# A change to a kernel

A Trainium2 kernel in Tile. Each change is traced through the code before it is run; then its result is given, and at the end why.

## The inputs

From the reference program:

~~~python
D_MODEL = 1024
BATCH = 1
SEQ = 256
DEPTH = 2
HEAD_DIM = 64
A_HEADS = 4
A_CONFIGS = ((128, 1), (512, 4), (2048, 16))
B_HEADS = 4
B_KV_HEADS = 2
B_WINDOW = 128
ROPE_THETA = 150000.0
C_HEADS = 8
C_KV_HEADS = 2
CMP_BLOCK = 32
CMP_STRIDE = 16
CMP_HIDDEN = 256
SEL_BLOCK = 64
SEL_TOPK = 16
C_WINDOW = 512
BLOCK = 128
REL_BUCKETS = 32
REL_MAX_DIST = 2048
D_FF = 4 * D_MODEL
MIX_WIDTH = (A_HEADS + B_HEADS + C_HEADS) * HEAD_DIM
DN_ALPHA = (2 * DEPTH) ** 0.25
DN_BETA = (8 * DEPTH) ** -0.25
LN_EPS = 1e-5
NEG = -1e30
FORCE = 1e4
IN_WIDTHS = (
    A_HEADS * HEAD_DIM, A_HEADS * HEAD_DIM, A_HEADS * HEAD_DIM,
    B_HEADS * HEAD_DIM, B_KV_HEADS * HEAD_DIM, B_KV_HEADS * HEAD_DIM,
    C_HEADS * HEAD_DIM,
    C_KV_HEADS * HEAD_DIM, C_KV_HEADS * HEAD_DIM,
    C_KV_HEADS * HEAD_DIM, C_KV_HEADS * HEAD_DIM,
    C_KV_HEADS * HEAD_DIM, C_KV_HEADS * HEAD_DIM,
    C_HEADS * 3,
)
N_IN = sum(IN_WIDTHS)
_drawn_inputs = setup_inputs
def setup_inputs(seed: int = 0) -> dict:
    key = jax.random.key(seed)
    ks = jax.random.split(key, 16)
    f32 = jnp.float32
    nrm = lambda k, shape, s: jax.random.normal(k, shape, f32) * s
    return {
        "x": nrm(ks[0], (BATCH, SEQ, D_MODEL), 1.0),
        "c": nrm(ks[1], (BATCH, D_MODEL), 1.0),
        "positions": jnp.broadcast_to(jnp.arange(SEQ, dtype=jnp.int32), (BATCH, SEQ)),
        "w_in": nrm(ks[2], (DEPTH, D_MODEL, N_IN), D_MODEL ** -0.5),
        "w_out": nrm(ks[3], (DEPTH, MIX_WIDTH, D_MODEL), DN_BETA * MIX_WIDTH ** -0.5),
        "rel_bias": nrm(ks[4], (REL_BUCKETS, A_HEADS + C_HEADS), 0.2),
        "sinks": nrm(ks[5], (DEPTH, B_HEADS), 1.0),
        "cmp_pos": nrm(ks[6], (DEPTH, 2, CMP_BLOCK, HEAD_DIM), 0.1),
        "cmp_w1": nrm(ks[7], (DEPTH, 2, CMP_BLOCK * HEAD_DIM, CMP_HIDDEN), (CMP_BLOCK * HEAD_DIM) ** -0.5),
        "cmp_w2": nrm(ks[8], (DEPTH, 2, CMP_HIDDEN, HEAD_DIM), CMP_HIDDEN ** -0.5),
        "mlp_w1": nrm(ks[9], (DEPTH, D_MODEL, D_FF), D_MODEL ** -0.5),
        "mlp_w2": nrm(ks[10], (DEPTH, D_FF, D_MODEL), DN_BETA * D_FF ** -0.5),
        "ada_w": nrm(ks[11], (DEPTH, D_MODEL, 6 * D_MODEL), 0.1 * D_MODEL ** -0.5),
        "ada_b": nrm(ks[12], (DEPTH, 6 * D_MODEL), 0.01),
        "ln_g": 1.0 + nrm(ks[13], (DEPTH, 2, D_MODEL), 0.02),
        "ln_b": nrm(ks[14], (DEPTH, 2, D_MODEL), 0.02),
    }
def setup_inputs(seed=0):
    import zlib
    import numpy as np
    out = dict(_drawn_inputs(seed))
    spreads = {}
    factors = {'rel_bias': 4.184, 'sinks': 8.0, 'cmp_pos': 5.082, 'ada_b': 4.644}
    for name, (base, spread) in spreads.items():
        noise = np.random.default_rng([zlib.crc32(name.encode()), seed]).standard_normal(out[name].shape)
        drawn = base * np.exp(spread * noise) if base else spread * noise
        out[name] = __import__('jax').numpy.asarray(drawn.astype(out[name].dtype))
    for name, factor in factors.items():
        out[name] = (out[name] * factor).astype(out[name].dtype)
    return out
~~~

## The kernel

This version passes the check below. Parts that the changes do not touch are left out, as marked.

~~~python
import math
from contextlib import ExitStack
import numpy as np
import concourse.bass as bass
import concourse.tile as tile
from concourse import mybir
from concourse._compat import with_exitstack
F32 = mybir.dt.float32
F32R = mybir.dt.float32r
I32 = mybir.dt.int32
AF = mybir.ActivationFunctionType
OP = mybir.AluOpType
AX = mybir.AxisListType
PSUM = bass.MemoryType.PSUM
DRAM = bass.MemoryType.DRAM
S, D, DEPTH, FF, N_IN = 256, 1024, 2, 4096, 2584
KC = D // 128
NCMP = 15
BIG = 1e30
LN_EPS = 1e-5
RT2 = math.sqrt(2.0)
GELU_C = math.sqrt(2.0 / math.pi)
NTOE = 384
AT = (4, 2, 6, 4, 5, 5)
GROUPS = ((0, 4, 0), (4, 8, 32))
_c = lambda o, n=64: list(range(o, o + n))
T_TILES = (
    [_c(1792, 128), _c(1920, 128), _c(2048, 128), _c(2304, 128)]
# ... lines 29 to 32 left out
VC_COLS = _c(2176, 128) + _c(2432, 128) + _c(2560, 24)
VAB_COLS = _c(512, 256) + _c(1152, 128)
NVC, NVAB = len(VC_COLS), len(VAB_COLS)
_FIRST = [c for t in T_TILES[:10] for c in t] + VC_COLS
NFIRST = len(_FIRST)
_LATE = [("t10", 0, 8, T_TILES[10]), ("vab0", 0, 4, VAB_COLS), ("vab1", 4, 4, VAB_COLS),
         ("t11", 0, 8, T_TILES[11] + T_TILES[12]), ("t13", 0, 8, T_TILES[13] + T_TILES[14])]
CHUNKS = [[(f"k{k}", k, 1, _FIRST) for k in range(KC)] + _LATE,
          [("vc0", 0, 6, VC_COLS), ("vc1", 6, 2, VC_COLS)]
          + [(f"t{t}", 0, 8, T_TILES[t] + T_TILES[t + 1]) for t in (0, 2, 4, 6, 8)] + _LATE]
CHUNK_OFF = [{}, {}]
# ... lines 44 to 48 left out
W_IN_SIZE = _o
MIX_ROWS = ([r for g in range(4) for r in _c(512 + 64 * g) + _c(512 + 64 * (g + 4))]
            + [r for t in range(2) for r in _c(256 + 64 * t) + _c(256 + 64 * (t + 2))]
            + _c(0, 256))
ADA = {1: (1024, 1536, 0, 512), 2: (4096, 4608, 3072, 3584)}
GATE = {3: 2048, 4: 5120}
def _consts():
# ... lines 56 to 73 left out
    vmask = (i[:, None] // 16 == np.arange(8)[None, :]).astype(np.float32)
    return np.concatenate([ident, swap64, swap32, maskb, cmask, cval, frq, sgn, mhalf, sel, vmask], axis=1)
def _onehot():
    d = (NTOE - 1 - 127) - np.arange(NTOE) + 0
# ... lines 78 to 88 left out
    out[32, 0] = np.where(ok, a, BIG)
    return out
CO = dict(ident=0, swap64=128, swap32=256, maskb=384, cmask=640, cval=672, frq=704, sgn=705, mhalf=706, sel=707, vmask=739)
NCO = 747
# ... lines 93 to 97 left out
def trunk_kernel(ctx: ExitStack, tc: tile.TileContext, a):
    nc = tc.nc
    pool = lambda name, bufs=1, **k: ctx.enter_context(tc.tile_pool(name=name, bufs=bufs, **k))
    cst = pool("cst")
    big = pool("big")
    raw = pool("raw", 4)
    spl = pool("spl", 10)
    att = pool("att")
    sm = pool("sm", 3)
    ps = pool("ps", 2, space=PSUM)
    dr = pool("dr", space=DRAM)
    p1 = cst.tile([128, NP1], F32, name="p1")
    nc.sync.dma_start(p1, a["p1"])
    def rawload(src, n=2048):
        t = raw.tile([128, 2048], F32, name="raw", tag="raw")
        nc.sync.dma_start(t[:, :n], src)
        return t
    def flat(src, off, n):
        return bass.AP(tensor=src.tensor, offset=src.offset + off, ap=[[n, 128], [1, n]])
    co = cst.tile([128, NCO], F32, name="co")
    ident = co[:, 0:128]
    sw64, sw32 = co[:, 128:256], co[:, 256:384]
    cc = lambda k, n: co[:, CO[k]:CO[k] + n]
    p2 = cst.tile([128, NP2], F32, name="p2")
    pp = lambda k, o, n: p2[:, P2[k] + o:P2[k] + o + n]
    se = cst.tile([128, 3, KC], F32, name="se")
    cT = p1[:, 0:KC]
# ... lines 125 to 129 left out
    crep = cst.tile([128, KC, 32], F32, name="crep")
    nc.vector.tensor_copy(crep, se[:, 2][:, :, None].to_broadcast([128, KC, 32]))
    hT = big.tile([128, 2, KC, S], F32R, name="hT")
    ones = cst.tile([128, 32], F32, name="ones")
    nc.vector.memset(ones, 1.0)
    ROUND = {}
    def gemv_mm(gv, t, kc, j, cols, width, start, stop):
        nc.tensor.matmul(gv[32 * j:32 * j + 32, :width], crep[:, kc, :], t[:, cols:cols + width],
                         start=start, stop=stop, tile_position=(0, 32 * j), skip_group_check=True)
    def parts(t, n, eng=None):
        hi = spl.tile([128, 1024], F32R, name="whi", tag="w")[:, :n]
        lo = spl.tile([128, 1024], F32R, name="wlo", tag="w")[:, :n]
        nc.scalar.activation(hi, t, AF.Copy)
        (eng or nc.vector).tensor_tensor(lo, t, hi.bitcast(F32), op=OP.subtract)
        return hi, lo
    def split(t, rows, n):
        out = []
        for piece in pieces(t, rows, n, out):
            piece()
        return out
    def pieces(t, rows, n, out, step=None):
        step = step or 1024 // n
        def piece(i, k):
            def run(eng=None):
                hi, lo = parts(t[:, i * n:(i + k) * n], k * n, eng)
                out.extend((hi[:, j * n:(j + 1) * n], lo[:, j * n:(j + 1) * n]) for j in range(k))
            return run
        return [piece(i, min(step, rows - i)) for i in range(0, rows, step)]
    def gemv(l, r, dve=False, early=0):
        gate = r in GATE
        w = 256 if gate else 512
        nk = 2 if gate else 1
        if dve:
            acc = [att.tile([128, D], F32, name="qk", tag="qk", bufs=3) for _ in range(1 if gate else 2)]
        else:
            gv = ps.tile([128, 512], F32, name="gv", tag="pt")
        ahead = []
        for st in range(KC // nk):
            load = lambda i: rawload(a["adag"][l, r - 3, i] if gate else a["ada"][l, r - 1, i])
            if st == 0 and early:
                ahead += [load(i) for i in range(early)]
                yield
            t = ahead[st] if st < len(ahead) else load(st)
            for k in range(nk):
                kc = st * nk + k
                if dve:
                    for i, ac in enumerate(acc):
                        src = t[:, (k + i) * D:(k + i + 1) * D]
                        if kc == 0:
# ... lines 179 to 185 left out
        if dve:
            gv = ps.tile([128, 512], F32, name="gv", tag="pt")
            for j in range(4):
                nc.tensor.matmul(gv[32 * j:32 * j + 32, :w], ones,
                                 acc[j * w // D][:, j * w % D:j * w % D + w], start=True, stop=True,
                                 tile_position=(0, 32 * j), skip_group_check=True)
        rs = u2("rs")
        nc.scalar.activation(rs[:, :w], gv[:, :w], AF.Copy)
        if gate:
# ... lines 195 to 199 left out
            gd = dr.tile([4, 256], F32, name=f"gd{l}{r}")
            nc.sync.dma_start(gd, rs[0:128:32, :256])
            G = big.tile([128, D], F32, name="G")
            nc.sync.dma_start(G, bass.AP(tensor=gd.tensor, offset=gd.offset, ap=[[0, 128], [1, D]]))
            ROUND[l, r] = G
            return
        tp = ps.tile([128, 4, 128], F32, name="tp", tag="pt")
        for i in range(4):
            nc.tensor.transpose(tp[:, i, :], rs[:, i * 128:(i + 1) * 128], ident)
        md = sm.tile([128, 4, 4], F32, name="md")
        ab = {(0, 2): 0, (1, 1): 1, (1, 2): 2}[l, r]
        nc.vector.tensor_tensor(md, tp[:, :, 0:128:32],
                                pp("ab", 16 * ab, 16).rearrange("p (i j) -> p i j", i=4), op=OP.add)
        sb = sm.tile([128, 2, 4, 2], F32, name="sb", bufs=3)
# ... lines 214 to 220 left out
    def filler(k):
        for _ in range(k):
            while fill:
                try:
                    next(fill[0])
                    break
                except StopIteration:
                    fill.pop(0)
    def first_h(kc):
        gv = ps.tile([128, 512], F32, name="gv", tag="pt")
# ... lines 231 to 238 left out
        md = sm.tile([128, 2], F32, name="md0")
# ... lines 240 to 246 left out
        nc.scalar.activation(hT[:, 0, kc], h32, AF.Copy)
        nc.vector.tensor_tensor(hT[:, 1, kc], h32, hT[:, 0, kc].bitcast(F32), op=OP.subtract)
    def first_chunk(kc, prs, vs):
        off, _, n = CHUNK_OFF[0][f"k{kc}"]
# ... lines 251 to 264 left out
    def wchunk(l, name):
        off, nk, n = CHUNK_OFF[l][name]
        t = rawload(flat(a["w_in"][l], off, nk * n), nk * n)
        return split(t, nk, n)
    def t_pair(w, n=2):
        o = ps.tile([128, n, S], F32, name="mm", tag="mm")
        for i in range(n):
            c = slice(i * 128, (i + 1) * 128)
            for kc in range(KC):
                hi, lo = w[kc]
                nc.tensor.matmul(o[:, i], hi[:, c], hT[:, 0, kc], start=kc == 0, stop=False, skip_group_check=True)
                nc.tensor.matmul(o[:, i], hi[:, c], hT[:, 1, kc], start=False, stop=False, skip_group_check=True)
                nc.tensor.matmul(o[:, i], lo[:, c], hT[:, 0, kc], start=False, stop=kc == KC - 1,
                                 skip_group_check=True)
        return o
    def v_mm(o, b, kc, hi, lo):
        t = slice(b * 128, (b + 1) * 128)
        nc.tensor.matmul(o, hT[:, 0, kc, t], hi, start=kc == 0, stop=False)
        nc.tensor.matmul(o, hT[:, 0, kc, t], lo, start=False, stop=False)
        nc.tensor.matmul(o, hT[:, 1, kc, t], hi, start=False, stop=kc == KC - 1)
    def v_tile(ws, b, n):
        o = ps.tile([128, n], F32, name="mmv", tag="mm")
        t = slice(b * 128, (b + 1) * 128)
        for x_, w_ in ((0, 0), (1, 0), (0, 1)):
            for kc in range(KC):
                nc.tensor.matmul(o, hT[:, x_, kc, t], ws[kc][w_], start=kc == 0 and x_ + w_ == 0,
                                 stop=kc == KC - 1 and w_ == 1)
        return o
    class Norm:
        def __init__(self, b, halves, G, lnb):
            self.b, self.halves, self.G, self.lnb = b, halves, G, lnb
            self.r = new_P().rearrange("p g k -> p (g k)")
            self.st = sm.tile([128, 2, 6], F32, name="st")
        def half(self, h):
            self.times(h)
            self.sums(h)
            self.spread(h)
        def times(self, h):
            self.tmp = u2("tmp")
            nc.vector.tensor_tensor(self.tmp, self.halves[h], self.G[:, h * 512:(h + 1) * 512], op=OP.mult)
        def sums(self, h):
            s = slice(h * 512, (h + 1) * 512)
            nc.vector.scalar_tensor_tensor(self.r[:, s], x[:, self.b, s], RT2, self.tmp, op0=OP.mult, op1=OP.add)
        def spread(self, h):
            nc.vector.bn_stats(self.st[:, h], self.r[:, h * 512:(h + 1) * 512])
        def stats(self):
            mv = self.mv = sm.tile([128, 2], F32, name="mv")
            nc.vector.bn_aggr(mv, self.st)
            ve = self.ve = sm.tile([128, 3], F32, name="ve")
            nc.vector.tensor_scalar(ve[:, 0:1], mv[:, 1:2], LN_EPS, None, op0=OP.add)
            nc.gpsimd.tensor_tensor(ve[:, 1:2], ve[:, 0:1], cc("mhalf", 1), op=OP.pow)
        def scaled(self):
            r, mv, ve = self.r, self.mv, self.ve
            nc.vector.scalar_tensor_tensor(ve[:, 2:3], mv[:, 0:1], -1.0, ve[:, 1:2], op0=OP.mult, op1=OP.mult)
            nc.scalar.activation(r[:, 512:], r[:, 512:], AF.Identity, bias=ve[:, 2:3], scale=ve[:, 1:2])
            nc.vector.tensor_scalar(r[:, :512], r[:, :512], mv[:, 0:1], ve[:, 1:2], op0=OP.subtract, op1=OP.mult)
        def keep(self, eng):
            for h in range(2):
                s = slice(h * 512, (h + 1) * 512)
                eng.tensor_tensor(x[:, self.b, s], self.r[:, s], self.lnb[:, 0, s], op=OP.mult)
                eng.tensor_tensor(x[:, self.b, s], x[:, self.b, s], self.lnb[:, 1, s], op=OP.add)
        def store(self):
            for h in range(2):
                s = slice(h * 512, (h + 1) * 512)
                nc.sync.dma_start(a["out"][0, self.b * 128:(self.b + 1) * 128, s], x[:, self.b, s])
    def load_ln(l, s):
        t = big.tile([128, 2, D], F32, name="lnb", bufs=1)
        for i, k in enumerate(("ln_g", "ln_b")):
            src = a[k]
            nc.sync.dma_start(t[:, i], bass.AP(tensor=src.tensor, offset=src.offset + (2 * l + s) * D,
                                               ap=[[0, 128], [1, D]]))
        return t
    class MakeH:
        def __init__(self, b, r, sb):
            self.t, self.r, self.sb = slice(b * 128, (b + 1) * 128), r, sb
            self.h32, self.tp = [None, None], [None, None]
        def turn(self, jj):
            tp = self.tp[jj] = ps.tile([128, 4, 128], F32, name="tp", tag="pt")
            for i in range(4):
                nc.tensor.transpose(tp[:, i, :], self.r[:, (jj * 4 + i) * 128:(jj * 4 + i + 1) * 128], ident)
        def modulate(self, jj):
            tp, sb = self.tp[jj], self.sb
            h3 = self.h32[jj] = u2("h32").rearrange("p (k t) -> p k t", k=4)
            for i in range(4):
                s_, b_ = sb[:, 0, i, jj:jj + 1], sb[:, 1, i, jj:jj + 1]
                if jj:
                    nc.scalar.activation(h3[:, i], tp[:, i], AF.Identity, bias=b_, scale=s_)
                else:
                    nc.vector.tensor_scalar(h3[:, i], tp[:, i], s_, b_, op0=OP.mult, op1=OP.add)
        def high(self, jj):
            nc.scalar.activation(hT[:, 0, jj * 4:jj * 4 + 4, self.t], self.h32[jj], AF.Copy)
        def low(self, jj):
            ks = slice(jj * 4, jj * 4 + 4)
            return nc.vector.tensor_tensor(hT[:, 1, ks, self.t], self.h32[jj], hT[:, 0, ks, self.t].bitcast(F32),
                                    op=OP.subtract)
    def transition(products, accs, G, lnb, rnd, before, work):
        N = [Norm(b, accs[b], G, lnb) for b in range(2)]
        H = [MakeH(b, N[b].r, ROUND[rnd]) for b in range(2)]
        E = mybir.EngineType
        with tc.manual_schedule(engines={E.DVE, E.Activation, E.Pool}):
            before[0]()
            for h in range(2):
                products(0, (h,))
                N[0].half(h)
            N[0].stats()
            before[1](nc.gpsimd)
            before[2](nc.gpsimd)
            N[0].scaled()
            for jj in range(2):
                H[0].turn(jj)
            products(1, (0, 1))
            H[0].modulate(0)
            H[0].modulate(1)
            N[1].times(0)
            H[0].high(0)
            H[0].high(1)
            for p in before[3:]:
                p(nc.gpsimd)
            H[0].low(0)
            N[1].sums(0)
            H[0].low(1)
            N[1].spread(0)
            N[1].half(1)
            N[1].stats()
            work[0](0)
            N[1].scaled()
            work[1](0)
            for jj in range(2):
                H[1].turn(jj)
            H[1].modulate(0)
            H[1].modulate(1)
            H[1].high(0)
            H[1].high(1)
            H[1].low(0)
            end = H[1].low(1)
            for b in range(2):
                N[b].keep(nc.gpsimd)
            for w in work:
                w(1)
        return end.ins
    bias = cst.tile([128, 12, 256], F32, name="bias")
    cosT = cst.tile([128, S], F32, name="cosT")
    sinT = cst.tile([128, S], F32, name="sinT")
    flip = cst.tile([128, 128], F32, name="flip")
    def bias_rows():
        oh = new_P().rearrange("p g k -> p (g k)")[:33, :2 * NTOE].rearrange("p (g n) -> p g n", g=2)
        nc.sync.dma_start(oh, a["oh"])
        nc.sync.dma_start(flip, a["flip"])
        rb = cst.tile([33, 64], F32, name="rb")
        nc.vector.memset(rb, 1.0)
        for h0, n, c in GROUPS:
            nc.sync.dma_start(rb[0:32, c:c + n], a["rel_bias"][:, h0:h0 + n])
        o = ps.tile([128, 512], F32, name="bt", tag="pt")
        for g, (h0, n, c) in enumerate(GROUPS):
            nc.tensor.matmul(o[c:c + 32, :NTOE], rb[:, c:c + 32], oh[:, g, :], start=True, stop=True,
                             tile_position=(0, c), skip_group_check=True)
        v = u2("bv")[:64, :NTOE]
        nc.vector.tensor_copy(v, o[:64, :NTOE])
        out = []
        for g, (h0, n, c) in enumerate(GROUPS):
            d = dr.tile([8, NTOE], F32, name=f"bd{g}")
            nc.gpsimd.dma_start(d[:n], v[c:c + n])
            out.append(d)
        return out
    def bias_tables(bd):
        for g, h0, n in ((1, 4, 4), (1, 8, 4), (0, 0, 4)):
            d = bd[g]
            t = new_P().rearrange("p h k -> p (h k)")
            nc.gpsimd.dma_start(t.rearrange("p (h k) -> p h k", h=n),
                              bass.AP(tensor=d.tensor, offset=d.offset + (4 * NTOE if h0 == 8 else 0),
                                      ap=[[1, 128], [NTOE, n], [1, 256]]))
            for i in range(0, n, 2):
                o = ps.tile([128, 512], F32, name="bt", tag="pt")
                nc.tensor.matmul(o, flip, t[:, i * 256:(i + 2) * 256], start=True, stop=True)
                nc.vector.tensor_copy(bias[:, h0 + i:h0 + i + 2, :].rearrange("p h k -> p (h k)"), o)
                yield
    def rope_tables():
        pi32 = att.tile([128, S], I32, name="pi32", tag="pTc", bufs=2)
        src = a["positions"]
        nc.sync.dma_start(pi32, bass.AP(tensor=src.tensor, offset=src.offset, ap=[[0, 128], [1, S]]))
        t = new_P()
        an, k, f = t[:, 0], t[:, 1], t[:, 2]
        nc.vector.tensor_copy(an, pi32)
        nc.vector.tensor_scalar(an, an, cc("frq", 1), None, op0=OP.mult)
        magic = 1.5 * 2 ** 23
        nc.vector.tensor_scalar(k, an, 1.0 / (2 * math.pi), magic, op0=OP.mult, op1=OP.add)
        nc.vector.tensor_scalar(k, k, magic, None, op0=OP.subtract)
        c1 = 6.28125
        c2 = float(np.round((2 * math.pi - c1) * 2 ** 20) / 2 ** 20)
        c3 = 2 * math.pi - c1 - c2
        for c in (c1, c2, c3):
            nc.vector.scalar_tensor_tensor(an, k, -c, an, op0=OP.mult, op1=OP.add)
        nc.vector.scalar_tensor_tensor(f, an, -1.0, an, op0=OP.mult, op1=OP.max)
        nc.vector.tensor_scalar(f, f, -1.0, math.pi / 2, op0=OP.mult, op1=OP.add)
        nc.scalar.activation(cosT, f, AF.Sin)
        nc.vector.tensor_scalar(k, an, -1.0, math.pi, op0=OP.mult, op1=OP.add)
        nc.vector.tensor_tensor(f, an, k, op=OP.min)
        nc.vector.tensor_scalar(k, an, -1.0, -math.pi, op0=OP.mult, op1=OP.add)
        nc.vector.tensor_tensor(f, f, k, op=OP.max)
        nc.scalar.activation(sinT, f, AF.Sin)
        nc.vector.tensor_scalar(sinT, sinT, cc("sgn", 1), None, op0=OP.mult)
    def softmax_head(s, P, mask, init, negm, den):
        nc.vector.tensor_tensor_reduce(out=P, in0=s, in1=mask, scale=1.0, scalar=init,
                                       op0=OP.add, op1=OP.min, accum_out=negm)
        nc.scalar.activation(P, P, AF.Exp, bias=negm, scale=-1.0, accum_out=den)
    def scale_P(act, P, by):
        if act:
            nc.scalar.activation(P, P, AF.Copy, scale=by)
        else:
            nc.vector.tensor_scalar(P, P, by, None, op0=OP.mult)
    def transposed(P, kb):
        tp = ps.tile([128, 4, 128], F32, name="tp", tag="pt")
        for g in range(4):
            nc.tensor.transpose(tp[:, g, :], P[:, g, kb * 128:(kb + 1) * 128], ident)
        pT = u2("pT")
        nc.scalar.activation(pT, tp.rearrange("p g q -> p (g q)"), AF.Copy)
        return pT
    def u2(name):
        return att.tile([128, 512], F32, name=name, tag="u2", bufs=11)
    def new_P():
        return att.tile([128, 4, S], F32, name="P", bufs=4)
    def mixed(MX, chunk, n, src, cnt):
        for i in range(0, cnt, 2):
            m = MX[(chunk + i) // 2]
            hi = m[:, 0, :, n * 128:(n + 1) * 128]
            lo = m[:, 1, :, n * 128:(n + 1) * 128]
            s3 = src[:, i:i + 2]
            nc.scalar.activation(hi, s3, AF.Copy)
            nc.vector.tensor_tensor(lo, s3, hi.bitcast(F32), op=OP.subtract)
    def c_unit(C, n, gp, kv):
        nk = 128 * (n + 1)
        qs = slice(n * 128, (n + 1) * 128)
        hs = slice(64 * kv, 64 * kv + 64)
        if n not in C.acc:
            C.acc[n] = ps.tile([128, 4, 128], F32, name="acc", tag="acc")
        acc = C.acc[n].rearrange("p g q -> p (g q)")
        P = new_P()
        sx = sm.tile([128, 3, 2, 2], F32, name="sxt")
        for i in range(2):
            g = 2 * gp + i
            s = ps.tile([128, 2, nk], F32, name="s", tag="sc")
# ... lines 506 to 515 left out
        for kb in range(n + 1):
            pT = transposed(P, kb)
            for br in range(2):
                nc.tensor.matmul(acc[hs, 256 * gp:256 * gp + 256],
                                 C.vc[:, kb, 128 * br + 64 * kv:128 * br + 64 * kv + 64],
                                 pT[:, 256 * br:256 * br + 256],
                                 start=gp == 0 and br == 0 and kb == 0, stop=False, skip_group_check=True)
    def c_cmp(C, n):
        qs = slice(n * 128, (n + 1) * 128)
        sc = ps.tile([128, 4, 2, 16], F32, name="sc", tag="sc")
        for g in range(4):
            nc.tensor.matmul(sc[:, g], C.q[g][:, qs], KCT, start=True, stop=True)
        t = att.tile([128, 8, 16], F32, name="cs")
        bc = lambda v: v[:, None, :].to_broadcast([128, 8, NCMP])
        rc = lambda v: v[:, :, None].to_broadcast([128, 8, NCMP])
        mrow = cc("cmask", 32)[:, n * 16:n * 16 + NCMP]
        vrow = cc("cval", 32)[:, n * 16:n * 16 + NCMP]
        ct = t[:, :, :NCMP]
        sx = sm.tile([128, 3, 8], F32, name="sx")
        nc.vector.tensor_tensor(ct, sc.rearrange("p g k c -> p (g k) c")[:, :, :NCMP], bc(mrow), op=OP.add)
        nc.vector.tensor_reduce(sx[:, 0], ct, axis=AX.X, op=OP.min)
        nc.vector.tensor_tensor(ct, ct, rc(sx[:, 0]), op=OP.subtract)
        nc.scalar.activation(ct, ct, AF.Exp, scale=-1.0)
        nc.vector.tensor_tensor(ct, ct, bc(vrow), op=OP.mult)
# ... lines 540 to 546 left out
        tp = ps.tile([128, 4, 128], F32, name="tp", tag="pt")
        nc.tensor.transpose(tp[:, 0, :], PC.rearrange("p h c -> p (h c)"), ident)
        pTc = att.tile([128, 256], F32, name="pTc", tag="pTc", bufs=2)
        pTc = pTc[:, :128]
        nc.scalar.activation(pTc, tp[:, 0, :], AF.Copy)
        for g in range(4):
            nc.tensor.matmul(C.acc[n][:, g, :], C.vcr[:, g].rearrange("p k d -> p (k d)"), pTc,
                             start=False, stop=g == 3, skip_group_check=True)
        mixed(C.MX, 0, n, C.acc[n], 4)
    def attn_ab(n, which, q_of, k_of, vcols, vtok, MX, l):
        nk = 128 * (n + 1)
        qs = slice(n * 128, (n + 1) * 128)
        P = new_P()
        sx = sm.tile([128, 4, 4], F32, name="sxt2")
        for pr in range(2):
            s = ps.tile([128, 2, nk], F32, name="s", tag="sc")
# ... lines 563 to 579 left out
        acc = ps.tile([128, 2, 128], F32, name="acc2", tag="acc")
        if which == "b":
            for kb in range(n + 1):
                for kv in range(2):
                    nc.tensor.matmul(acc.rearrange("p g q -> p (g q)")[64 * kv:64 * kv + 64],
                                     vtok[:, kb, vcols + 64 * kv:vcols + 64 * kv + 64],
                                     pTs[kb][:, 256 * kv:256 * kv + 256], start=kb == 0, stop=kb == n,
                                     skip_group_check=True)
            mixed(MX, 4, n, acc, 2)
        else:
            for pr in range(2):
                for e in range(2):
                    h = 2 * pr + e
                    for kb in range(n + 1):
                        nc.tensor.matmul(acc[64 * e:64 * e + 64, pr, :],
                                         vtok[:, kb, vcols + 64 * h:vcols + 64 * h + 64],
                                         pTs[kb][:, 128 * h:128 * h + 128], start=kb == 0, stop=kb == n,
                                         skip_group_check=True)
            mixed(MX, 6, n, acc, 2)
    PC = cst.tile([128, 8, 16], F32, name="PC")
    nc.vector.memset(PC, 0.0)
    KCT = cst.tile([128, 2, 16], F32, name="KCT")
    nc.vector.memset(KCT, 0.0)
    nsink = [cst.tile([128, 4], F32, name=f"nsink{l}") for l in range(DEPTH)]
    def compress(l, ct, C):
        Fs = [u2("F").rearrange("p (c a b) -> p c a b", c=16, a=2) for _ in range(2)]
        v = att.tile([128, 4, 32], F32, name="u", bufs=1)
        for i, F in enumerate(Fs):
            nc.gpsimd.memset(F.rearrange("p c a b -> p (c a) b")[:, :, NCMP:], 0.0)
            sw = ps.tile([128, S], F32, name="sw", tag="pt")
            nc.tensor.matmul(sw, sw64, ct[:, i], start=True, stop=True)
            pos = pp("pos", (2 * l + i) * 16, 16)
            for kv in range(2):
                for par in range(2):
                    hs = slice(64 * par, 64 * par + 64)
                    src = (ct[:, i] if kv == par else sw)[hs]
                    view = bass.AP(tensor=src.tensor, offset=src.offset + par,
                                ap=[src.ap[0], [2, 16], [16, NCMP]])
                    eng = nc.gpsimd if kv == par else nc.vector
                    eng.tensor_tensor(F[hs, :, kv, :NCMP], view, pos[hs, :, None].to_broadcast([64, 16, NCMP]),
                                            op=OP.add)
        yield
        for i, F in enumerate(Fs):
            o = ps.tile([128, S], F32, name="cp", tag="mm")
# ... lines 624 to 630 left out
            pt = att.tile([128, S], F32, name="cpt", bufs=1)
            nc.scalar.activation(pt, o, AF.Copy)
            hid = ps.tile([128, 2, 32], F32, name="hid", tag="sc")
            for half in range(2):
                nc.tensor.matmul(hid[:, half], pt[:, half * 128:(half + 1) * 128], cc("sel", 32),
                                 start=True, stop=True)
            nc.vector.tensor_copy(v[:, 2 * i:2 * i + 2], hid)
            yield
        w = att.tile([128, 4, 32], F32, name="uw", bufs=1)
# ... lines 640 to 643 left out
        gK = att.tile([128, 2, 32], F32, name="gK", bufs=1)
        nc.vector.scalar_tensor_tensor(gK, w[:, 0:2], 1.0, v[:, 0:2], op0=OP.add, op1=OP.mult)
        gV = att.tile([128, 2, 4, 32], F32, name="gV", bufs=1)
        for half in range(2):
            rep = lambda z: z[:, 2 + half, None, :].to_broadcast([128, 4, 32])
            nc.vector.scalar_tensor_tensor(gV[:, half], rep(w), 1.0, rep(v), op0=OP.add, op1=OP.mult)
        w2 = pp("w2", l * 256, 256).rearrange("p (i h n) -> p i h n", i=2, h=2)
        o = ps.tile([128, 64], F32, name="cv", tag="sc")
# ... lines 652 to 659 left out
        o = ps.tile([128, 64], F32, name="cv2", tag="sc")
# ... lines 661 to 669 left out
    def rope(o, n, scale):
        t = u2("ct").rearrange("p (n t) -> p n t", n=2)[:, :n]
        nc.scalar.activation(t, o, AF.Copy, scale=scale)
        r = u2("rp").rearrange("p (n t) -> p n t", n=2)[:, :n]
        for i in range(n):
            sw = ps.tile([128, S], F32, name="sw", tag="pt")
            nc.tensor.matmul(sw, sw32, t[:, i], start=True, stop=True)
            nc.vector.tensor_tensor(r[:, i], sw, sinT, op=OP.mult)
            nc.vector.tensor_tensor(t[:, i], t[:, i], cosT, op=OP.mult)
            nc.vector.tensor_tensor(r[:, i], r[:, i], t[:, i], op=OP.add)
        return r
    def qk():
        return att.tile([128, 4, S], F32, name="qk", tag="qk", bufs=3)
    QS = -0.125
    xT = big.tile([128, KC, S], F32, name="x", tag="x")
    prs = [ps.tile([128, 2, S], F32, name="mm", tag=t)
           for t in ("pt", "sc", "sc", "mm", "mm")]
    vs = [ps.tile([128, NVC], F32, name="mmv", tag="acc") for _ in range(2)]
    btab = iter(())
# ... lines 689 to 695 left out
        if kc == AT[1]:
            bd = bias_rows()
        if kc == AT[2]:
            nc.sync.dma_start(p2, a["p2"])
        if kc == AT[3]:
            btab = bias_tables(bd)
        if kc == AT[4]:
            rope_tables()
        if kc >= AT[5]:
            next(btab, None)
    for _ in btab:
        pass
    for l in range(DEPTH):
        nc.vector.tensor_scalar(nsink[l], pp("sink", 4 * l, 4), -1.0, None, op0=OP.mult)
    fill += [gemv(0, 3), gemv(0, 2)]
    x = None
    for l in range(DEPTH):
        C = type("C", (), {})()
        C.acc = {}
        vc = C.vc = u2("vc").rearrange("p (n t) -> p n t", n=2)
        gt = C.gt = att.tile([128, 2, 24], F32, name="gt")
        def vc_out(b, o):
            nc.scalar.activation(vc[:, b], o[:, :256], AF.Copy)
            nc.scalar.activation(gt[:, b], o[:, 256:], AF.Exp, scale=-1.0)
        def gates():
            nc.vector.tensor_scalar(gt, gt, 1.0, None, op0=OP.add)
            nc.vector.reciprocal(gt, gt)
        KK = C.KK = u2("KK").rearrange("p (n t) -> p n t", n=2)
        qC = qk()
        C.q = [qC[:, g] for g in range(4)]
        ct = u2("ct").rearrange("p (n t) -> p n t", n=2)
        vab = att.tile([128, 2, NVAB], F32, name="vab")
        B = {}
        def vab_out():
            ws = wchunk(l, "vab0") + wchunk(l, "vab1")
            for b in range(2):
                nc.scalar.activation(vab[:, b], v_tile(ws, b, NVAB), AF.Copy)
        def bk_out():
            B["k"] = rope(t_pair(wchunk(l, "t10"), 1), 1, 1.0)[:, 0]
        def q_out(i, o):
            nc.scalar.activation(qC[:, 2 * i:2 * i + 2], o, AF.Copy, scale=QS)
        def a_out(i):
            if i == 0:
                B["a"] = qk()
            nc.scalar.activation(B["a"][:, 2 * i:2 * i + 2], t_pair(wchunk(l, ("t11", "t13")[i])), AF.Copy,
                                 scale=(QS, 1.0)[i])
        def b_unit(n):
            attn_ab(n, "b", lambda h: B["q"][64 * (h // 2):64 * (h // 2) + 64, h % 2],
                    lambda h: B["k"][64 * (h // 2):64 * (h // 2) + 64], 256, vab, MX, l)
        def a_unit(n):
            attn_ab(n, "a", lambda h: B["a"][64 * (h % 2):64 * (h % 2) + 64, h // 2],
                    lambda h: B["a"][64 * (h % 2):64 * (h % 2) + 64, 2 + h // 2], 0, vab, MX, l)
        MX = C.MX = [att.tile([128, 2, 2, S], F32R, name="mx", bufs=4) for _ in range(4)]
        unit = lambda n, gp, kv: c_unit(C, n, gp, kv)
        if l == 0:
            nc.scalar.activation(KK, prs[1], AF.Copy)
            q_out(0, prs[2])
            for b in range(2):
                vc_out(b, vs[b])
            gates()
            q_out(1, prs[3])
            nc.scalar.activation(ct, prs[0], AF.Copy)
            B["q"] = rope(prs[4], 2, QS)
            cmp = compress(l, ct, C)
            next(cmp)
            step = lambda: next(cmp)
            todo = [bk_out, vab_out, step, step, lambda: a_out(0), step, lambda: a_out(1), lambda: None]
        else:
            ws, wk = [], []
            before = []
            for name, out in (("vc0", ws), ("vc1", ws), ("t2", wk)):
                off, nk, n = CHUNK_OFF[l][name]
                before += pieces(rawload(flat(a["w_in"][l], off, nk * n), nk * n), nk, n, out)
            def first(b):
                o = v_tile(wk, b, 256)
                t = u2("kr")[:, :256]
                nc.scalar.activation(t, o, AF.Copy)
                tp = ps.tile([128, 4, 128], F32, name="tp", tag="pt")
                for i in range(2):
                    nc.tensor.transpose(tp[:, i], t[:, i * 128:(i + 1) * 128], ident)
                nc.scalar.activation(KK[:, :, b * 128:(b + 1) * 128], tp[:, :2], AF.Copy)
            finish((l, 1), before, (lambda b: vc_out(b, v_tile(ws, b, NVC)), first))
            fill.append(gemv(1, 3, True))
            gates()
            q_out(0, t_pair(wchunk(l, "t4")))
            q_out(1, t_pair(wchunk(l, "t6")))
            def ct_out():
                nc.scalar.activation(ct, t_pair(wchunk(l, "t0")), AF.Copy)
            def bq_out():
                B["q"] = rope(t_pair(wchunk(l, "t8")), 2, QS)
            cmp = compress(l, ct, C)
            step = lambda: next(cmp)
            def both(*fs):
                return lambda: [f() for f in fs]
            todo = [both(ct_out, step), bq_out, step, both(bk_out, step), vab_out, step,
                    lambda: a_out(0), lambda: a_out(1)]
        for i, (n, gp, kv) in enumerate((n, gp, kv) for n in range(2) for gp in range(2) for kv in range(2)):
            unit(n, gp, kv)
            todo[i]()
            filler(1)
        c_cmp(C, 0)
        c_cmp(C, 1)
        for n in range(2):
            b_unit(n)
            filler(1)
        for n in range(2):
            a_unit(n)
            filler(1)
        if l == 0:
            x = big.tile([128, 2, D], F32, name="x", tag="x")
            nc.sync.dma_start(x, a["x"])
        filler(100)
        lnb = load_ln(l, 0)
        accs = [[ps.tile([128, 512], F32, name="wo", tag=t) for _ in range(2)] for t in ("mm", "sc")]
        WO = []
        def wo(b, c2, hs):
            for k, h in ((k, h) for k in range(2) for h in hs):
                c = 2 * c2 + k
                hi, lo = WO[c]
                mh, ml = MX[c2][:, 0, k, b * 128:(b + 1) * 128], MX[c2][:, 1, k, b * 128:(b + 1) * 128]
                s = slice(h * 512, h * 512 + 512)
                o = accs[b][h]
                nc.tensor.matmul(o, mh, hi[:, s], start=c == 0, stop=False)
                nc.tensor.matmul(o, mh, lo[:, s], start=False, stop=False)
                nc.tensor.matmul(o, ml, hi[:, s], start=False, stop=c == 7)
        for c2 in range(2):
            WO.extend(split(rawload(a["w_out"][l, c2]), 2, 1024))
            for b in range(2):
                wo(b, c2, (0, 1))
        for c2 in range(2, 4):
            WO.extend(split(rawload(a["w_out"][l, c2]), 2, 1024))
        NG = FF // 256
        W1, W2, FT = {}, {}, {}
        def w1_steps(g):
            W1[g] = []
            return pieces(rawload(a["mlp_w1"][l, g]), 8, 256, W1[g])
        def load_w1(g):
            for p in w1_steps(g):
                p()
        def new_f():
            return att.tile([128, 2, 2, S], F32R, name="mx", bufs=4)
        def m1_rows(g, b):
            if b == 0:
                FT[g] = new_f()
            o = v_tile(W1[g], b, 256)
            t = u2("fr")
            nc.scalar.activation(t[:, :256], o, AF.Relu)
            nc.scalar.activation(t[:, 256:], t[:, :256], AF.Square)
            tp = ps.tile([128, 4, 128], F32, name="tp", tag="pt")
            for i in range(2):
                nc.tensor.transpose(tp[:, i], t[:, 256 + i * 128:384 + i * 128], ident)
            ts = slice(b * 128, (b + 1) * 128)
            nc.scalar.activation(FT[g][:, 0, :, ts], tp[:, :2], AF.Copy)
            nc.vector.tensor_tensor(FT[g][:, 1, :, ts], tp[:, :2], FT[g][:, 0, :, ts].bitcast(F32), op=OP.subtract)
        def m1(g):
            load_w1(g)
            f = FT[g] = new_f()
            o = t_pair(W1[g])
            rs = new_P().rearrange("p (a k) t -> p a k t", a=2)
            nc.scalar.activation(rs[:, 0], o, AF.Relu)
            nc.scalar.activation(rs[:, 1], rs[:, 0], AF.Square)
            nc.scalar.activation(f[:, 0], rs[:, 1], AF.Copy)
            nc.vector.tensor_tensor(f[:, 1], rs[:, 1], f[:, 0].bitcast(F32), op=OP.subtract)
        def load_w2(g):
            W2[g] = split(rawload(a["mlp_w2"][l, g]), 2, 1024)
        def m2(g, b, hs):
            f = FT[g]
            t = slice(b * 128, (b + 1) * 128)
            for i, h in ((i, h) for i in range(2) for h in hs):
                o = accs[b][h]
                s = slice(h * 512, h * 512 + 512)
                hi, lo = W2[g][i]
                first, lastk = g == 0 and i == 0, g == NG - 1 and i == 1
                nc.tensor.matmul(o, f[:, 0, i, t], hi[:, s], start=first, stop=False)
                nc.tensor.matmul(o, f[:, 0, i, t], lo[:, s], start=False, stop=False)
                nc.tensor.matmul(o, f[:, 1, i, t], hi[:, s], start=False, stop=lastk)
        EARLY = 2
        before = [p for g in range(EARLY) for p in w1_steps(g)]
        end = transition(lambda b, h: [wo(b, c2, h) for c2 in (2, 3)], accs, ROUND[l, 3], lnb, (l, 2), before,
                         [lambda b, g=g: m1_rows(g, b) for g in range(EARLY)])
        fill.append(gemv(l, 4, True))
        if l == 0:
            fill += [gemv(1, 1, True), gemv(1, 2, True)]
        lnb = load_ln(l, 1)
        accs = [[ps.tile([128, 512], F32, name="m2", tag=t) for _ in range(2)] for t in ("acc", "sc")]
        for g in range(NG - 2):
            if g + 2 < NG:
                m1(g + 2)
            load_w2(g)
            for b in range(2):
                m2(g, b, (0, 1))
            with tc.issue_after(end):
                filler(1 + g % 2)
        filler(100)
        for g in (NG - 2, NG - 1):
            load_w2(g)
        tail = lambda b, h, m2=m2: [m2(g, b, h) for g in (NG - 2, NG - 1)]
        if l < DEPTH - 1:
            finish = lambda *z, tail=tail, accs=accs, G=ROUND[l, 4], lnb=lnb: transition(tail, accs, G, lnb, *z)
        else:
            for b in range(2):
                n = Norm(b, accs[b], ROUND[l, 4], lnb)
                for h in range(2):
                    tail(b, (h,))
                    n.half(h)
                n.stats()
                n.scaled()
                n.keep(nc.vector)
                n.store()
def _layout(i):
    np32 = lambda v: np.ascontiguousarray(v)
    x, c = np.asarray(i["x"])[0], np.asarray(i["c"])[0]
    w_in, w_out = np.asarray(i["w_in"]), np.asarray(i["w_out"])
    ada_w, ada_b = np.asarray(i["ada_w"]), np.asarray(i["ada_b"])
    ln_g, ln_b = np.asarray(i["ln_g"]), np.asarray(i["ln_b"])
    o = {}
    o["xT"] = x.T.reshape(KC, 128, S).transpose(1, 0, 2).copy()
    o["x"] = x.reshape(2, 128, D).transpose(1, 0, 2)
    o["positions"] = np.asarray(i["positions"]).reshape(1, S)
    o["co"], o["oh"], o["flip"] = _consts(), _onehot(), np.eye(128, dtype=np.float32)[::-1]
    o["rel_bias"] = np.asarray(i["rel_bias"])
    parts = []
    for l in range(DEPTH):
        for _, k0, nk, cols in CHUNKS[l]:
            w = w_in[l][k0 * 128:(k0 + nk) * 128][:, cols]
            parts.append(w.reshape(nk, 128, len(cols)).transpose(1, 0, 2).ravel())
    o["w_in"] = np.concatenate(parts).reshape(DEPTH, W_IN_SIZE)
    o["w_out"] = w_out[:, MIX_ROWS].reshape(DEPTH, 4, 2, 128, D).transpose(0, 1, 3, 2, 4).reshape(DEPTH, 4, 128, 2 * D)
    w1 = np.asarray(i["mlp_w1"])
    o["mlp_w1"] = w1.reshape(DEPTH, KC, 128, 16, 256).transpose(0, 3, 2, 1, 4).reshape(DEPTH, 16, 128, 2048)
    w2 = np.asarray(i["mlp_w2"])
# ... lines 927 to 943 left out
    for l, r in ((0, 2), (1, 1), (1, 2)):
        v = np.stack([ada_b[l][s:s + 512].reshape(4, 128) for s in ADA[r]], 1)
        p2.append(v.reshape(16, 128).T)
    for l, s in ((0, 0), (0, 1), (1, 0)):
        for v in (ln_g, ln_b):
            p2.append(v[l, s].reshape(2, 4, 128).transpose(1, 0, 2).reshape(8, 128).T)
    p2.append(np.asarray(i["cmp_pos"]).reshape(DEPTH * 2 * 16, 128).T)
    p2.append(np.asarray(i["cmp_w2"]).reshape(DEPTH, 2, 2, 128, 64).transpose(3, 0, 1, 2, 4).reshape(128, 512))
    p2.append(np.broadcast_to(np.asarray(i["sinks"]).reshape(1, 8), (128, 8)))
    o["p2"] = np.concatenate(p2, 1)
    o["ln_g"], o["ln_b"] = ln_g, ln_b
    return {k: np32(v) for k, v in o.items()}
def kernel(**inputs):
    import concourse.bacc as _bacc
# ... lines 958 to 960 left out
    for name, v in _layout(inputs).items():
        arrays[f"in_{name}_dram"] = v
        args[name] = nc.dram_tensor(f"in_{name}_dram", v.shape, mybir.dt.from_np(v.dtype), kind="ExternalInput").ap()
    args["out"] = nc.dram_tensor("out_0_dram", (1, S, D), F32, kind="ExternalOutput").ap()
    with tile.TileContext(nc) as tc:
        trunk_kernel(tc, args)
    r = _run(nc, [arrays], core_ids=[0])
    return r.results[0]["out_0_dram"]
~~~

## The check

Each version is built for the chip and then run in the instruction-level simulator with its race detector on. The run must end, and the outputs must be finite and agree with the reference within bounds. A version can fail by a data race, a semaphore race, a deadlock, NaN or inf, wrong values, a read of memory that it has not written, or a refusal by the build. The simulator fills memory that was never written with NaN and refuses most reads of bytes that still belong to an earlier tile. Tile gives a tile its slot at its first write; tiles of one tag take their slots in the order in which the code first writes them, while other ready work may be reordered; a deadlock over slots is found when the kernel is built.

## Change 1, to the kernel above

~~~diff
--- before.py
+++ after.py
@@ -378,29 +378,35 @@
             N[1].times(0)
             H[0].high(0)
             H[0].high(1)
-            for p in before[3:]:
-                p(nc.gpsimd)
+            before[3](nc.gpsimd)
             H[0].low(0)
             N[1].sums(0)
             H[0].low(1)
             N[1].spread(0)
             N[1].half(1)
             N[1].stats()
-            work[0](0)
+            late = [work[0](0)]
+            for p in before[4:]:
+                p(nc.gpsimd)
+            late.append(work[1](0))
             N[1].scaled()
-            work[1](0)
             for jj in range(2):
                 H[1].turn(jj)
             H[1].modulate(0)
             H[1].modulate(1)
+            for f in late:
+                if f:
+                    f()
             H[1].high(0)
             H[1].high(1)
             H[1].low(0)
             end = H[1].low(1)
             for b in range(2):
                 N[b].keep(nc.gpsimd)
-            for w in work:
-                w(1)
+            late = [w(1) for w in work]
+            for f in late:
+                if f:
+                    f()
         return end.ins
     bias = cst.tile([128, 12, 256], F32, name="bias")
     cosT = cst.tile([128, S], F32, name="cosT")
@@ -770,7 +776,7 @@
                 o = v_tile(wk, b, 256)
                 t = u2("kr")[:, :256]
                 nc.scalar.activation(t, o, AF.Copy)
-                tp = ps.tile([128, 4, 128], F32, name="tp", tag="pt")
+                tp = ps.tile([128, 4, 128], F32, name="tp", tag="acc")
                 for i in range(2):
                     nc.tensor.transpose(tp[:, i], t[:, i * 128:(i + 1) * 128], ident)
                 nc.scalar.activation(KK[:, :, b * 128:(b + 1) * 128], tp[:, :2], AF.Copy)
@@ -841,12 +847,13 @@
             t = u2("fr")
             nc.scalar.activation(t[:, :256], o, AF.Relu)
             nc.scalar.activation(t[:, 256:], t[:, :256], AF.Square)
-            tp = ps.tile([128, 4, 128], F32, name="tp", tag="pt")
+            tp = ps.tile([128, 4, 128], F32, name="tp", tag="acc")
             for i in range(2):
                 nc.tensor.transpose(tp[:, i], t[:, 256 + i * 128:384 + i * 128], ident)
             ts = slice(b * 128, (b + 1) * 128)
             nc.scalar.activation(FT[g][:, 0, :, ts], tp[:, :2], AF.Copy)
-            nc.vector.tensor_tensor(FT[g][:, 1, :, ts], tp[:, :2], FT[g][:, 0, :, ts].bitcast(F32), op=OP.subtract)
+            return lambda: nc.vector.tensor_tensor(FT[g][:, 1, :, ts], tp[:, :2], FT[g][:, 0, :, ts].bitcast(F32),
+                                                   op=OP.subtract)
         def m1(g):
             load_w1(g)
             f = FT[g] = new_f()
~~~

### Trace

1. Hunks in diff order.
 - `transition`: `for p in before[3:]` becomes `before[3](nc.gpsimd)`. The remainder `before[4:]` moves after `work[0](0)`, and `work[1](0)` moves ahead of `N[1].scaled()`. Results go into `late`, called after `H[1].modulate(1)`. At the end, both `w(1)` calls run and then their results. Touched: tag "w" (10 slots), hT, "mm", "u2", and the DVE, ACT and Pool orders.
 - `first`: its `tp` goes from tag "pt" to "acc" (one bank, 2 slots).
 - `m1_rows`: the same retag. The DVE subtract that writes `FT[g][:, 1, :, ts]` is returned as a lambda, so `tp` lives longer.

2. Does `before[3]` exist, and what is in `before[4:]`? In the MLP call, `w1_steps` gives `pieces(raw, 8, 256)` with step 1024 // 256 = 4, so 2 pieces per group. With EARLY = 2 that is 4 pieces, indices 0 to 3, and `before[4:]` is empty.
 In the `finish` call NVC = 128 + 128 + 24 = 280 and the step is 3. Then vc0 (6 rows) gives 2 pieces, vc1 (2 rows) gives 1 and t2 (8 rows of 256) gives 2: 5 in all. Index 3 is t2's first half and index 4 its second. Both calls index validly.

3. Does each work item have its weights when it is traced? In MLP, `work[0]` reads W1[0], filled by pieces 0 and 1. `work[1]` reads W1[1], filled by pieces 2 and 3, all called earlier.
 In `finish`, `work[0]` is `vc_out(b, v_tile(ws, b, NVC))`, which needs 8 entries of `ws`: 3 + 3 + 2 from pieces 0 to 2. `work[1]` is `first`, which reads `wk[0..7]`; piece 3 appends 4 and piece 4 appends 4, and piece 4 stands before `late.append(work[1](0))`. A list index out of range was the danger here, and the line order rules it out.

4. Are the values in `late` callable or None? `m1_rows` now ends in `return lambda:` and the work entry `lambda b, g=g: m1_rows(g, b)` passes it on. `vc_out` and `first` end without return, so `if f:` skips None. Each lambda closes over its own call's `tp`, `ts` and `g`; the loop variable `f` of `transition` is not theirs. All four are called, twice two, before `return end.ins`. No FT low part is left unwritten: g = 0, 1 and b = 0, 1 all run before `m2(0, ...)` is traced.

5. "acc" slots, MLP call. The current `accs` hold "mm" and "sc". The "acc" tag's earlier users are `C.acc[0]`, `C.acc[1]` and the `acc2` tiles, each last read by `mixed`, all traced before the `wo` products.
 First trip: `work[0](0)` takes one slot and `work[1](0)` the other, and both stay held until `late` runs. Nothing else asks for "acc" in between, since `H[1].turn` uses "pt". Then the two subtracts free both. Last trip: `work[0](1)` and `work[1](1)` take the two, freed by the final loop. Only then does `accs` for "m2" claim tag "acc". Two wanted, two there.

6. "acc" slots, `finish` call. Here `accs[0]` are the two "acc" tiles of m2 and `accs[1]` the "sc" ones. Can `first(0)` wait for a bank that only later work frees? The last reader of `accs[0][h]` is `N[0].half(h)`, through `times`, near the top of the DVE order. So both are free long before `first(0)`; `N[1]` reads "sc". `first` frees its `tp` with the KK copy on ACT at once. The next "acc" writers, `C.acc`, come after `finish`.

7. Could the fixed orders form a cycle? Under `manual_schedule` DVE, ACT and Pool keep code order; PE is not in the set.
 - ACT: `high(0)`, `high(1)`, hi of piece 3, acts of `work[0](0)`, hi of piece 4 (if any), acts of `work[1](0)`, `N[1].scaled`, modulate(1), `H[1].high`.
 - DVE: `low(0)`, sums, `low(1)`, spread, `half(1)`, stats, scaled, modulate(0), late subtracts, `H[1].low`.
 - Pool: lo of piece 3, the `OP.pow` of `N[1].stats`, lo of piece 4, later `keep`.
 The ACT part of `work[0](0)` waits on matmuls that need hT for b = 0, finished by DVE `low(1)`, which needs only `H[0].high` on ACT ahead of it. Lo of piece 4 waits on its hi, behind `work[0](0)` on ACT, which needs pieces 0 to 2 only. `work[1](0)` then waits on that lo. Pool's pow precedes it and waits on DVE stats, which wait on `products(1, ...)`. DVE's scaled needs pow. No arrow returns to an earlier instruction.

8. Do late subtracts block anything they depend on? They need `tp` and the FT hi copy on ACT, which stands before `N[1].scaled` on ACT. `H[1].turn` needs the scaled rows and a "pt" pair, freed by `H[0].modulate`. Those come before the subtracts on DVE, and modulate waits only on these. So that order is acyclic also.

9. Tag "w": 10 slots. At `finish` the two W2 groups hold 8 and piece 0 the other 2. Pieces 1 to 4 need 8 slots freed by `products(0)` and `products(1)`. Those PE matmuls need only W2, FT and `accs`, nothing from late ACT work. Piece 4 asks later than before, so it cannot be starved more. In MLP the piece order is unchanged.

10. "mm": each `v_tile` takes one of 2 slots. In MLP both were the `accs[0]` banks, read last by `N[0].half(1)`. `work[0](0)` and `work[1](0)` drain on ACT (Relu, or the `vc_out` or `kr` copies) with no deferred reader. Does the deferred lambda read `o`? No, only `tp` and FT.

11. "u2": 11 slots. The `fr` or `kr` tile of `work[1](0)` now precedes `H[1]`'s h32. Its readers are ACT and PE instructions of the same work item. At that place `H[0]`'s two h32 are released by its `low`; vc and KK stay live. The total stays well under 11.

12. Data hazards. Does H[1] writing hT disturb the moved `first(0)`? `v_tile(wk, 0, 256)` reads columns 0 to 127 and `H[1].high` writes 128 to 255. FT slots: tag "mx" has 4; FT[0] and FT[1] replace MX[0] and MX[1], whose `wo` reads precede the transition. The Trainium skill says two engines on one PSUM bank and quadrant at once collide; ACT and DVE both read `tp`, but Tile tracks accesses and generates the semaphores for that pair.

13. Legality: the subtract is the same instruction, DVE with one PSUM input and an SBUF output, which the Trainium skill allows (at most one PSUM tensor input). `tp` is 512 fp32, one bank. Pool receives only SBUF operands: the raw piece and hi. `end` is still `H[1].low(1)`, so `issue_after(end)` finds a DVE instruction.

14. Weighing. `gemv`, `c_unit`, `c_cmp`, `attn_ab` and `compress` are partly left out; the printed parts show no holder of "acc" across a transition. The riskiest new access is the deferred read of `tp` by the returned lambda. It is closed by the two "acc" slots matching the two open work items, with both lambdas called before the next pair. No fault was met on the way, so the forecast is that the version passes.

Verdict before the run: it passes the check (chance of passing: 88 in 100).

### Result

The version passed the check.

## Why change 1 passed

A near version deadlocked:

~~~text
DeadlockException: Deadlock detected!
Tile whi_2152 (needed by I-2154, InstActivation from kernel.py::142) is waiting for a slot of tag 'w' of pool 'spl' (bufs=10); all of that tag's slots are held by whi_1852, whi_1893, whi_1897, whi_1952, whi_2148, wlo_1853, wlo_1894, wlo_1898, wlo_1953, wlo_2149.
Tile raw_2315 (needed by I-2316, InstDMACopy from kernel.py::113) is waiting for a slot of tag 'raw' (without tag= or offset=, a tile's tag is its name) of pool 'raw' (bufs=4); all of that tag's slots are held by raw_2146, raw_2211, raw_2246, raw_2250.
[cut]
~~~

From that version to this one:

~~~diff
--- before.py
+++ after.py
@@ -777,5 +777,5 @@
                 t = u2("kr")[:, :256]
                 nc.scalar.activation(t, o, AF.Copy)
-                tp = ps.tile([128, 4, 128], F32, name="tp", tag="pt")
+                tp = ps.tile([128, 4, 128], F32, name="tp", tag="acc")
                 for i in range(2):
                     nc.tensor.transpose(tp[:, i], t[:, i * 128:(i + 1) * 128], ident)
@@ -848,5 +848,5 @@
             nc.scalar.activation(t[:, :256], o, AF.Relu)
             nc.scalar.activation(t[:, 256:], t[:, :256], AF.Square)
-            tp = ps.tile([128, 4, 128], F32, name="tp", tag="pt")
+            tp = ps.tile([128, 4, 128], F32, name="tp", tag="acc")
             for i in range(2):
                 nc.tensor.transpose(tp[:, i], t[:, 256 + i * 128:384 + i * 128], ident)
~~~

The risky place is the deferred read of `tp` in `m1_rows`. The returned subtract is called only after `H[1].modulate(1)`, so both work items' `tp` tiles stay held until then. `H[1].turn(jj)` writes its own two `tp` tiles under tag "pt", and pool `ps` has 2 slots per tag.

With both work tiles on "pt", `H[1].turn` waits for slots that only the subtracts free. DVE keeps code order under `manual_schedule`. The subtracts therefore stand behind `H[1].modulate(0)`, which needs the tile that `H[1].turn` would write. That is a cycle. In this version `tag="acc"` in `m1_rows` breaks it: the two work tiles fill the two "acc" slots, and "pt" stays free for `turn`.

The near version differs only in the two tags, and it deadlocked. Its printed waits are on `w` and `raw` (`whi_2152`, `raw_2315`). Likely these are downstream: the following `m1(2)` wants `w` slots while W1 pieces are still held by stalled work. The "pt" wait is not in the printed part of the message.

In `first`, `tp` is drained at once by the KK copy and nothing is deferred, so that retag is likely not needed; not run alone.

The rule (slot at first write, one tag in code order) is the stated behaviour of the check; the slot count and order come from the code.

On a chip. No chip run of this version is shown, and a pass in the simulator leaves that open.

The trace in hindsight. Steps 5 and 8 decided it: "Two wanted, two there" for "acc", and "a "pt" pair, freed by `H[0].modulate`". They give the real reason, though no step says what "pt" would have done.

Step 5 is false in one list: "The "acc" tag's earlier users are `C.acc[0]`, `C.acc[1]` and the `acc2` tiles, each last read by `mixed`". `vs` also has `tag="acc"` and is read by `vc_out`; in the second layer the m2 `accs` and the `tp` of `first` come earlier too. All are drained earlier, so the conclusion stands.

Step 11's "well under 11" gives no total and was a guess; the build's success settles that no slot deadlock arises there. Its "now precedes `H[1]`'s h32" is no change: the earlier code also called `work[1](0)` before `H[1].modulate`, and what moved is its place before `N[1].scaled()`. Other recounts hold: 2 + 2 pieces, 5 pieces, 8 + 2 "w" slots.

To carry over. When a tile's last reader is deferred past later work on an engine kept in code order, check whether that later work needs a slot of the same tag, counting the held tiles against the tag's slots.
